# A change to a kernel

A Trainium2 kernel in raw Bass. Each change is traced through the code before it is run; then its result is given, and at the end why.

## The inputs

From the reference program:

~~~python
D_MODEL = 1024
BATCH = 1
SEQ = 128
DEPTH = 2
DEC_BATCH = 1
DEC_SEQ = 512
PAST_LEN = 128
GRID_W = 64
HEAD_DIM = 64
H_A = 4
H_B = 8
H_C = 8
KV_C = 2
NA_KH = 8
NA_KW = 16
ROPE_THETA = 10000.0
N_EXPERTS = 16
N_GROUPS = 4
EXPERTS_PER_GROUP = N_EXPERTS // N_GROUPS
TOP_K = 2
D_EXPERT = 256
Q_BLOCK = 128
N_BRANCH = 3
BRANCH_W = H_B * HEAD_DIM
LN_EPS = 1e-5
RMS_EPS = 1e-6
IN_SPLITS = (2 * H_A * HEAD_DIM, 2 * H_A * HEAD_DIM, H_A * 2 * HEAD_DIM,
             H_B * HEAD_DIM, H_B * HEAD_DIM, H_B * HEAD_DIM,
             H_C * HEAD_DIM, KV_C * HEAD_DIM, KV_C * HEAD_DIM)
V_PIECES = (2, 5, 8)
kernel_name = 'hybrid_diffusion_parallel_mixer_step'
~~~

The reference program's inputs, by name, type and shape:

~~~text
x_prompt: float32 [1, 128, 1024]
x_sample: float32 [1, 512, 1024]
c: float32 [1, 1024]
cache_a_k: float32 [1, 2, 128, 2, 4, 64]
cache_a_v: float32 [1, 2, 128, 4, 128]
cache_b_k: float32 [1, 2, 128, 8, 64]
cache_b_v: float32 [1, 2, 128, 8, 64]
cache_c_k: float32 [1, 2, 128, 2, 64]
cache_c_v: float32 [1, 2, 128, 2, 64]
c_ctx: float32 [1024]
w_mod: float32 [2, 1024, 6144]
b_mod: float32 [2, 6144]
w_in: float32 [2, 1024, 3840]
w_gate: float32 [2, 1024, 3072]
b_gate: float32 [2, 3072]
lam: float32 [2, 4, 64]
a_subln: float32 [2, 128]
rpb: float32 [2, 8, 15, 31]
c_qnorm: float32 [2, 64]
c_knorm: float32 [2, 64]
w_br: float32 [2, 3, 512, 1024]
w_o: float32 [2, 1024, 1024]
ln_g: float32 [2, 2, 1024]
ln_b: float32 [2, 2, 1024]
w_router: float32 [1024, 16]
router_bias: float32 [16]
moe_w1: float32 [2, 16, 1024, 256]
moe_w3: float32 [2, 16, 1024, 256]
moe_w2: float32 [2, 16, 256, 1024]
~~~

## The kernel

This version passes the check below. Parts that the changes do not touch are left out, as marked.

~~~python
import math
import numpy as np
import concourse.bass as bass
from concourse import mybir
from contextlib import ExitStack
D = 1024
KB = D // 128
DEPTH = 2
LAT = 4
NT = LAT + 1
CTX = LAT
TOK = NT * 128
LTOK = LAT * 128
HD = 64
NE = 16
DE = 256
GRID_W, ROWS, NA_KW, NA_KH = 64, 8, 16, 8
GW = GRID_W // LAT
# ... lines 19 to 25 stand in the diff
CHUNKS = {0: (0, 1, 2), 1: (3, 4, 5), 2: (6, 7)}
CHUNK_TYPE = ("q", "k", "v", "q", "k", "v", "q", "kv")
def piece_order():
    order = []
    for cg in MOD_FIRST:
        order += [("mod", cg, 0), ("mod", cg, 1)]
    for br in range(3):
# ... lines 33 to 50 left out
def units(br):
    if br == 0:
        return [("lat", h) for h in range(4)] + [("ctx", 0)]
    return [("lat", h) for h in range(8)] + [("ctx", 0), ("ctx", 1)]
def key_steps(br, u):
# ... lines 56 to 58 left out
    for kt in range(LAT):
        rs = [r for r in range(LAT) if kt in key_tiles(br, r)]
        steps.append((kt, rs[0], rs[-1] + 1))
    return steps
def build_kernel(nc, A, OUT):
# ... lines 64 to 66 left out
    def sb(name, shape):
        return ctx.enter_context(nc.sbuf_tensor(name, shape, f32))
# ... lines 69 to 73 left out
    with ctx:
        ring = sb("ring", [128, SLOTS, PIECE])
        hT = sb("hT", [128, KB, TOK])
        zT = sb("zT", [128, KB, TOK])
        ident = sb("ident", [128, 128])
        sel = sb("sel", [128, 2])
        cosT = sb("cosT", [128, LAT, HD])
        sinT = sb("sinT", [128, LAT, HD])
        mask = sb("mask", [128, LAT, 3 * GW])
        cs = sb("cs", [128, KB, 32])
        half = sb("half", [128, 16])
        wr = sb("wr", [128, KB, NE])
        rbias = sb("rbias", [128, NE])
        eidx = sb("eidx", [128, NE])
        par = sb("par", [128, 48 + 24 + 128 + 64 + 64 + 256 + 2])
        bmod, bgate = par[:, 0:48], par[:, 48:72]
        subln, qnw, knw = par[:, 72:200], par[:, 200:264], par[:, 264:328]
        lam, laminit = par[:, 328:584], par[:, 584:586]
        nlam = sb("nlam", [128, 1])
        modcol = sb("modcol", [128, 48, 2])
        gsm = sb("gsm", [128, 2, 512])
# ... lines 95 to 98 left out
        iota1 = sb("iota1", [128, 128])
        ebase = sb("ebase", [128, 2, NE])
        idx = ctx.enter_context(nc.sbuf_tensor("idx", [128, NE + 1], u32))
        yrow = ctx.enter_context(nc.sbuf_tensor("yrow", [128, 2, NT], u32))
        ovi = ctx.enter_context(nc.sbuf_tensor("ovi", [128, EXTRA + 1], i32))
# ... lines 104 to 112 stand in the diff
        KT = area(2560, 6144).rearrange("p (s t) -> p s t", s=8)
        V = area(8704, 3072).rearrange("p (t e) -> p t e", t=6)
        oT = area(11776, 2560).rearrange("p (b t) -> p b t", b=4)
# ... lines 116 to 125 stand in the diff
        x = area(0, 5120).rearrange("p (t n) -> p t n", t=NT)
        rows = area(5120, 6144).rearrange("p (a n) -> p a n", a=6)
        rowsB = area(22912, 2048).rearrange("p (a n) -> p a n", a=2)
        SH = area(14336, 2048).rearrange("p (v n) -> p v n", v=2)
        SC = area(16384, 2048).rearrange("p (v n) -> p v n", v=2)
        G1 = area(18432, 2048).rearrange("p (v n) -> p v n", v=2)
        h2 = area(20992, 2048).rearrange("p (s n) -> p s n", s=2)
        yg = area(25472, 512)
        route = area(11776, 20 * NT * NE).rearrange("p (a t e) -> p a t e", a=20, t=NT)
        lnst = area(13376, 32)
        wts = area(13408, 2 * NT).rearrange("p (k t) -> p k t", k=2)
        ovf = area(13424, 2 * (EXTRA + 1)).rearrange("p (a j) -> p a j", a=2)
        ovq = area(13472, 6 * 64).rearrange("p (a c) -> p a c", a=6)
        ovt = area(16384, 2 * EXTRA * 64).rearrange("p (a j c) -> p a j c", a=2, j=EXTRA)
        G2 = area(14336, 2048).rearrange("p (v n) -> p v n", v=2)
# ... lines 141 to 143 left out
        ysb = area(18432, 2048).rearrange("p (s n) -> p s n", s=2)
        he = area(23040, 512).rearrange("p (s m t) -> p s m t", s=2, m=2)
        sig = area(23552, 256).rearrange("p (m t) -> p m t", m=2)
        hot = area(23808, 640).bitcast(bf16).rearrange("p (s t n) -> p s t n", s=2, t=NT)
        Y1 = zf.rearrange("p (t n) -> p t n", t=NT)
        Y2 = area(20480, 5120).rearrange("p (t n) -> p t n", t=NT)
        ps = ctx.enter_context(nc.psum_tensor("ps", [128, 8, 512], f32))
        def flat(bank, n):
            return ps[:, bank:bank + 2, :].rearrange("p b n -> p (b n)")[:, 0:n]
# ... lines 153 to 164 left out
        pe_at = sem("diff_out_transposed")
        pe_gate, pe_br, pe_y = sem("gate_ready"), sem("branch_ready"), sem("y_ready")
        pe_rt, pe_h, pe_e = sem("router_ready"), sem("hidden_ready"), sem("expert_ready")
        a_chain, v_chain, g_chain = sem("act_chain"), sem("dve_chain"), sem("pool_chain")
        a_mod, a_hT, a_copy, a_qk = sem("mod_rows_kept"), sem("hT_ready"), sem("unit_copied"), sem("qk_kept")
        a_exp, a_pt, a_oT, a_sg = sem("exp_ready"), sem("probsT_kept"), sem("diff_oT_kept"), sem("sigmoid_ready")
# ... lines 171 to 180 left out
        v_mod, v_unit, v_bias, v_max = sem("mod_columns_ready"), sem("unit_normed"), sem("bias_added"), sem("max_ready")
        v_rinv, v_prow, v_oev, v_anorm = sem("rinv_ready"), sem("probs_normed"), sem("o_kept"), sem("diff_out_normed")
# ... lines 183 to 187 left out
        g_rs, g_mb, g_zero = sem("rstd_ready"), sem("bias_masked"), sem("kT_zeroed")
# ... lines 189 to 192 left out
            def step(self, ins, s, wait=True):
                ins.then_inc(s, 1)
                self.n[s.num] = self.n.get(s.num, 0) + 1
                if wait:
                    self.eng.wait_ge(s, self.n[s.num])
# ... lines 198 to 210 left out
        UN = [(br, i, u) for br in range(3) for i, u in enumerate(units(br))]
        FIRST_UNIT = [0, 5, 15, 25]
        RW = [(g, r) for g in range(len(UN)) for r in range(4)]
        SCORES = [(g, r, m) for g, r in RW for m in range(2 if UN[g][0] == 0 else 1)]
        BIAS = [(g, r) for g, r in RW if UN[g][0] == 1 and UN[g][2][0] == "lat"]
        KS = [(g, j) for g in range(len(UN)) for j in range(len(key_steps(UN[g][0], UN[g][2])))]
        sc_at = {k: i for i, k in enumerate(SCORES)}
        ks_at = {k: i for i, k in enumerate(KS)}
        rw_at = {k: i for i, k in enumerate(RW)}
# ... lines 220 to 226 stand in the diff
            if 0 <= u < len(us) and i < (n or len(key_steps(br, us[u]))):
# ... lines 228 to 234 stand in the diff
            j = i - (4 if UN[SCORES[i][0]][0] == 1 else 2)
# ... lines 236 to 247 stand in the diff
        def further_ranks(ch, j):
            emask, rk = route[:, 12, 0, :], route[:, 13, :, 0]
            col = slice(j, j + 1) if isinstance(j, int) else j
            ch.step(nc.vector.tensor_scalar(emask, ebase[:, 1, :], 3.0, None, ALU.mult), v_chain)
            ch.step(nc.vector.tensor_scalar(emask, emask, ovf[:, 0, col], None, ALU.is_equal), v_chain)
            ch.step(nc.vector.tensor_tensor(route[:, 14], route[:, 9], emask.unsqueeze(1).to_broadcast([128, NT, NE]), ALU.mult), v_chain)
            ch.step(nc.vector.reduce_sum(rk.unsqueeze(2), route[:, 14], axis=AX.X), v_chain)
            ch.step(nc.vector.tensor_scalar(rk, rk, ovf[:, 1, col], None, ALU.subtract), v_chain)
        def norm_stats(ch, t):
# ... lines 257 to 261 left out
            ch.step(nc.vector.tensor_scalar(small[:, 34 + o:35 + o], st[:, 13:14], LN_EPS, None, ALU.add), v_lnv)
# ... lines 263 to 267 left out
        def norm_gain(ch, t, k):
            ch.step(nc.vector.tensor_tensor(x[:, t, :], x[:, t, :], rows[:, 2 + k, :], ALU.mult), v_chain)
            ch.step(nc.vector.tensor_tensor(x[:, t, :], x[:, t, :], rows[:, 4 + k, :], ALU.add), v_x)
# ... lines 271 to 278 left out
        with nc.Block() as block:
# ... lines 280 to 282 left out
            def _(sp):
# ... lines 284 to 288 left out
                for lo in range(NE, NE + EXTRA, NT):
                    n = min(NT, NE + EXTRA - lo)
                    sp.dma_start(A["y_rows"][lo:lo + n], A["x"][0:n]).then_inc(y_init, 16)
# ... lines 292 to 294 left out
            def _(pool):
                nc.gpsimd.memset(half[:], -0.5).then_inc(g_rs, 1)
            @block.scalar
            def _(act):
# ... lines 299 to 301 left out
            def _(dve):
# ... lines 303 to 310 left out
        with nc.Fori(0, DEPTH) as layer:
            with nc.Block() as block:
                @block.sync
                def _(sp):
# ... lines 315 to 332 left out
                def _(pool):
# ... lines 334 to 338 left out
                    for lo, par_ in ((0, 1), (64, 0)):
                        for sl in range(par_, 8, 2):
                            ch.step(nc.gpsimd.memset(KT[lo:lo + 64, sl, 0:640], 0.0), g_zero)
                    def powers(dst, src):
                        ch.step(nc.gpsimd.tensor_tensor(dst, src, half[:, 0:dst.shape[1]], ALU.pow), g_rs)
                    def masked_bias(h):
                        pool.wait_ge(bias_in, 16 * (h + 1))
                        if h >= 2:
                            pool.wait_ge(v_bias, 4 * (h - 1))
                        for g in range(LAT):
                            tiles = key_tiles(1, g)
                            n, u0 = len(tiles), GW * (tiles[0] - g + 1)
                            o = MB[:, h % 2, MB_AT[g]:MB_AT[g] + 128 * n].rearrange("p (k r c) -> p k r c", k=n, r=ROWS)
                            w = WB[:, :, u0:u0 + GW * n].rearrange("p r (k c) -> p k r c", c=GW)
                            m = mask[:, g, u0:u0 + GW * n].rearrange("p (k c) -> p k c", c=GW).unsqueeze(2).to_broadcast([128, n, ROWS, GW])
                            ch.step(nc.gpsimd.tensor_tensor(o, w, m, ALU.add), g_mb)
                    for br in range(3):
                        ns, vw = (8, 512) if br < 2 else (4, 128)
                        if br:
                            pool.wait_ge(pe_pv, last_ks(FIRST_UNIT[br] - 1) + 1)
                        pool.dma_start(KT[:, 0:ns, 640:768], A["cache_kT"][layer, br][:, 0:ns, :]).then_inc(cache_k_in, 16)
# ... lines 360 to 365 stand in the diff
                        for c in CHUNKS[br]:
                            if c in (6, 7):
                                for t in range(NT):
                                    pool.wait_ge(v_sq, 5 + 5 * (c - 6) + t + 1)
                                    nh = 8 if c == 6 else 2
                                    powers(small[:, 8:8 + nh], small[:, 0:nh])
                            i = PU.index((br, c, CTX))
                            typ = CHUNK_TYPE[c]
                            if typ in ("k", "kv"):
# ... lines 375 to 379 left out
                                if typ == "k":
                                    pool.dma_start(OUT[("ak", "bk")[br]][layer], tok[:, q % 2, 0:512]).then_inc(new_k_out, 16)
                                else:
                                    pool.dma_start(OUT["ck"][layer].rearrange("t (h d) -> t h d", h=2),
                                                   tok[:, q % 2, 0:256].rearrange("p (h a d) -> p h a d", h=2, a=2)[:, :, 0, :]).then_inc(new_k_out, 16)
# ... lines 385 to 389 left out
                        n = len(units(br))
                        for ui in range(n + 2):
# ... lines 392 to 394 left out
                            if br == 1 and ui < 7:
                                masked_bias(ui + 1)
                                if ui < 6:
                                    pool.dma_start(WB[:], A["bias"][layer, ui + 2]).then_inc(bias_in, 16)
# ... lines 399 to 435 left out
                def _(pe):
                    piece, owed, waited = [0], [0], set()
                    def take(kind, j=0):
                        i = piece[0] + j
                        assert PIECES[i][0] == kind, (PIECES[i], kind)
                        if i not in waited:
                            waited.add(i)
# ... lines 443 to 454 left out
                    def mod_sum(cg):
# ... lines 456 to 458 left out
                        if cg in MOD_LATER and MOD_LATER.index(cg) in (3, 6):
                            pe.wait_ge(v_oev, FIRST_UNIT[1 if MOD_LATER.index(cg) == 3 else 2])
# ... lines 461 to 493 left out
                    def transpose_unit(q):
# ... lines 495 to 501 left out
                        for b in range(2 if c == 7 else 4):
                            last = nc.tensor.transpose(ps[:, 4 + q % 2, 128 * b:128 * b + 128],
                                                       tok[:, q % 2, 128 * b:128 * b + 128], ident[:])
# ... lines 505 to 532 left out
                    def scores(g, r):
                        br, ui, u = UN[g]
                        for m in range(2 if br == 0 else 1):
                            i = sc_at[(g, r, m)]
                            j = score_before(i)
                            if j is not None:
                                gg, rr, _ = SCORES[j]
                                if (gg, rr) in bias_at:
                                    pe.wait_ge(v_bias, bias_at[(gg, rr)] + 1)
                                else:
                                    pe.wait_ge(a_exp, j + 1)
                            b = score_bank(i)
                            hh = (u[1] if u[0] == "lat" else r + 4 * u[1]) + 4 * m
                            slot = hh if br < 2 else 2 * (hh // 4) + hh % 2
                            t = r if u[0] == "lat" else CTX
                            q = QT[:, hh // 2, 128 * t:128 * t + 128]
                            if u[0] == "ctx":
                                last = nc.tensor.matmul(ps[:, b, 0:128], q, KT[:, slot, 512:640], start=True, stop=True)
# ... lines 551 to 558 stand in the diff
                        i = ks_at[(g, j)]
                        if j == 0:
                            pe.wait_ge(v_prow, 4 * g + 4)
                        if i >= 2:
                            pe.wait_ge(a_pt, i - 1)
                        kt, r0, r1 = key_steps(br, u)[j]
                        for r in range(r0, r1):
                            at = tile_at(br, u, r, kt)
                            last = nc.tensor.transpose(ps[:, 4 + i % 2, 128 * r:128 * r + 128],
                                                       P[:, g % 2, r, 128 * at:128 * at + 128], ident[:])
                        last.then_inc(pe_pt, 1)
                    def mix_values(g, j):
                        br, ui, u = UN[g]
                        i = ks_at[(g, j)]
                        pe.wait_ge(a_pt, i + 1)
                        if j == 0 and g >= 2:
                            pe.wait_ge(v_oev, g - 1)
                            if br == 0:
                                pe.wait_ge(a_oT, g - 1)
                        kt, r0, r1 = key_steps(br, u)[j]
                        n = len(key_steps(br, u))
                        ob = 6 + g % 2
                        if br == 0:
                            for r in range(r0, r1):
                                h = u[1] if u[0] == "lat" else r
                                last = nc.tensor.matmul(ps[:, ob, 128 * r:128 * r + 128], PT[:, i % 3, 128 * r:128 * r + 128],
                                                        V[:, kt, 128 * h:128 * h + 128],
                                                        start=j == 0 and r == 0, stop=j == n - 1, skip_group_check=True)
                        elif u[0] == "ctx":
                            for r in range(4):
                                h = 4 * u[1] + r
                                vh = h if br == 1 else h // 4
                                last = nc.tensor.matmul(ps[64 * (h % 2):64 * (h % 2) + 64, ob, 128 * (r // 2):128 * (r // 2) + 128],
                                                        V[:, kt, 64 * vh:64 * vh + 64], PT[:, i % 3, 128 * r:128 * r + 128],
                                                        start=r < 2, stop=True, skip_group_check=True)
                        else:
                            h = u[1]
                            vh = h if br == 1 else h // 4
                            last = nc.tensor.matmul(ps[64 * (h % 2):64 * (h % 2) + 64, ob, 128 * r0:128 * r1],
                                                    V[:, kt, 64 * vh:64 * vh + 64], PT[:, i % 3, 128 * r0:128 * r1],
                                                    start=j == 0, stop=j == n - 1, skip_group_check=True)
                        last.then_inc(pe_pv, 1)
                    def attend(br):
# ... lines 602 to 604 left out
                        pe.wait_ge(g_zero, 8)
                        pe.wait_ge(cache_k_in, 16 * (br + 1))
                        pe.wait_ge(cache_v_in, 16 * (br + 1))
                        pe.wait_ge(a_mod, n_cg[0])
                        pe.wait_ge(a_gs, n_cg[0] - 4)
# ... lines 610 to 621 stand in the diff
                                                               tok[:, g % 2, 128 * r:128 * r + 128], ident[:])
                                last.then_inc(pe_at, 1)
                    def merge(br):
                        for mg in range(2):
                            for gate, mm_ in ((True, 0), (True, 1), (False, 0), (False, 1), (True, 2), (True, 3), (False, 2), (False, 3)):
                                i = 8 * br + 4 * mg + mm_
                                b = 4 * (i % 2)
                                if gate:
                                    if i >= 2:
                                        pe.wait_ge(a_sg, i - 1)
                                    if i == 8 * br + 1:
                                        pe.wait_ge(v_oev, FIRST_UNIT[br + 1])
# ... lines 634 to 745 left out
                def _(act):
# ... lines 747 to 765 left out
                    def modulate(first, sc, sh):
                        for k in range(KB):
                            act.wait_ge(pe_xT, first + k + 1)
                            b = 2 * (k % 2)
                            for v, (dst, src) in enumerate(((hT[:, k, 0:512], ps[:, b, :]), (hT[:, k, 512:640], ps[:, b + 1, 0:128]))):
                                ch.step(nc.scalar.activation(dst, src, ACT.Identity, scale=modcol[:, sc + k, v:v + 1],
# ... lines 772 to 782 left out
                    def keep_unit(q):
# ... lines 784 to 786 left out
                        src = ps[:, 4 + q % 2, 0:128 * nb].rearrange("p (b t) -> p b t", b=nb)
                        if CHUNK_TYPE[c] == "q":
                            ch.step(nc.scalar.activation(QT[:, :, 128 * t:128 * t + 128], src, ACT.Copy, scale=HD ** -0.5), a_qk)
                        else:
                            for lo in (0, 64):
                                dst = KT[lo:lo + 64, 0:2 * nb, 128 * t:128 * t + 128].rearrange("p (b a) t -> p b a t", a=2)[:, :, lo // 64, :]
                                ch.step(nc.scalar.copy(dst, src[lo:lo + 64]), a_qk)
                    def project(br):
                        for c in CHUNKS[br]:
                            keep_mod(MOD_LATER[c])
                            for t in range(NT):
                                i = PU.index((br, c, t))
                                if i in AU:
                                    act.wait_ge(pe_acc, i + 1)
                                    if CHUNK_TYPE[c] in ("v", "kv"):
                                        if t == CTX and br:
                                            act.wait_ge(new_v_out, 16 * br)
                                        dst, src = (V[:, t, :], ps[:, i % 4, :]) if c < 7 else (V[:, t, 0:128], ps[:, i % 4, 128:256])
                                    else:
                                        q = QU.index(i)
                                        tok_free(q)
                                        dst, src = tok[:, q % 2, :], ps[:, i % 4, :]
                                    ch.step(nc.scalar.copy(dst, src), a_copy)
# ... lines 810 to 815 left out
                    def exps(g, r):
                        br, ui, u = UN[g]
                        w = width(br, u, r)
                        for m in range(2 if br == 0 else 1):
                            i = sc_at[(g, r, m)]
                            act.wait_ge(v_max, i + 1)
                            if m == 0:
                                dst = P[:, g % 2, r, 0:w]
                                if g >= 2:
                                    act.wait_ge(pe_pt, last_ks(g - 2) + 1)
                            else:
                                dst = P1[:, rw_at[(g, r)] % 2, 0:w]
                                if rw_at[(g, r)] >= 2:
                                    act.wait_ge(v_prow, rw_at[(g, r)] - 1)
                            src = dst if (g, r) in bias_at else flat(score_bank(i), w)
                            ch.step(nc.scalar.activation(dst, src, ACT.Exp, bias=nmax[:, i % 16:i % 16 + 1],
                                                         accum_out=rsum[:, i % 16:i % 16 + 1]), a_exp)
                    def keep_probs(g, j):
                        br, ui, u = UN[g]
                        i = ks_at[(g, j)]
                        act.wait_ge(pe_pt, i + 1)
                        if i >= 3:
                            act.wait_ge(pe_pv, i - 2)
                        kt, r0, r1 = key_steps(br, u)[j]
                        ch.step(nc.scalar.copy(PT[:, i % 3, 128 * r0:128 * r1], ps[:, 4 + i % 2, 128 * r0:128 * r1]), a_pt)
                    def attend(br):
# ... lines 842 to 851 stand in the diff
                                    ch.step(nc.scalar.copy(oT[:, g, 0:512], src), a_oT)
                                else:
                                    ch.step(nc.scalar.copy(oT[:, :, 512:640], src.rearrange("p (b t) -> p b t", b=4)), a_oT)
                    for br in range(3):
                        project(br)
                        attend(br)
                        for m in range(KB):
# ... lines 859 to 862 left out
                            ch.step(nc.scalar.activation(sg[br][:, i % 2, :], flat(4 * (i % 2), 640), ACT.Sigmoid,
                                                         bias=bgate[:, i:i + 1]), a_sg)
                    for t in range(NT):
                        scale_tile(act, ch, t, t + 1)
                        if t >= 1:
# ... lines 868 to 871 left out
                            ch.step(nc.scalar.copy(hT[:, :, 128 * keep_h2:128 * keep_h2 + 128], flat(6, 1024).rearrange("p (k t) -> p k t", k=KB)), a_hT)
# ... lines 873 to 875 left out
                    ch.step(nc.scalar.copy(hT[:, :, 128 * CTX:TOK], flat(6, 1024).rearrange("p (k t) -> p k t", k=KB)), a_hT)
                    act.wait_ge(pe_rt, NT)
                    ch.step(nc.scalar.activation(route[:, 0].rearrange("p t e -> p (t e)"), ps[:, 5, 0:NT * NE], ACT.Sigmoid), a_rt)
                    def keep_tokens(e):
# ... lines 880 to 882 left out
                        ch.step(nc.scalar.copy(xgT[:, e % 2].rearrange("p k t -> p (k t)"), flat(2, 1024)), a_xg)
                    def keep_output(e):
# ... lines 885 to 887 left out
                        ch.step(nc.scalar.copy(ysb[:, e % 2, :], flat(4, 1024)), a_y)
# ... lines 889 to 903 left out
                def _(dve):
# ... lines 905 to 908 left out
                    lp = tmpA[:, 0:128].rearrange("p (a n) -> p a n", a=2)
# ... lines 910 to 912 left out
                    ch.step(V_.tensor_tensor(nlam[:], small[:, 3:4], small[:, 2:3], ALU.subtract), v_chain)
                    ch.step(V_.tensor_tensor(nlam[:], nlam[:], laminit[:, 0:1], ALU.subtract), v_chain)
                    ch.step(V_.tensor_scalar(subln, subln, laminit[:, 1:2], None, ALU.mult), v_chain)
                    def mod_columns(cg):
# ... lines 917 to 919 left out
                        b = bmod[:, 4 * cg:4 * cg + 4].unsqueeze(2).to_broadcast([128, 4, 2])
                        scale = cg in (2, 3)
                        ch.step(V_.tensor_tensor(dst, ps[:, 7, 0:8].rearrange("p (b v) -> p b v", v=2), b, ALU.add), v_chain if scale else v_mod)
                        if scale:
                            ch.step(V_.tensor_scalar(dst, dst, 1.0, None, ALU.add), v_mod)
                    for cg in MOD_FIRST:
                        mod_columns(cg)
                    def rope(dst, src, t, nh, s):
                        c = cosT[:, t, :].unsqueeze(1).to_broadcast([128, nh, HD])
                        sn = sinT[:, t, :].rearrange("p (i b) -> p i b", b=2)
                        sp2 = src.rearrange("p h (i b) -> p h i b", b=2)
                        tb = tmpB[:, 0:HD * nh].rearrange("p (h i b) -> p h i b", h=nh, b=2)
                        ch.step(V_.tensor_tensor(dst, src, c, ALU.mult), v_chain)
                        for a in range(2):
                            sa = sn[:, :, a].unsqueeze(1).to_broadcast([128, nh, HD // 2])
                            ch.step(V_.tensor_tensor(tb[:, :, :, a], sp2[:, :, :, 1 - a], sa, ALU.mult), v_chain)
                        ch.step(V_.tensor_tensor(dst, dst, tb.rearrange("p h i b -> p h (i b)"), ALU.add), s)
                    def mean_squares(n, w):
# ... lines 938 to 943 stand in the diff
                        return a
                    def unit(i):
                        br, c, t = PU[i]
                        q = QU.index(i)
                        dve.wait_ge(pe_acc, i + 1)
# ... lines 949 to 953 left out
                        if c in (0, 1):
                            rope(tok[:, q % 2, :].rearrange("p (h d) -> p h d", d=HD), ps[:, i % 4, :].rearrange("p (h d) -> p h d", d=HD), t, 8, v_unit)
                            return
                        nh = 8 if c == 6 else 2
                        w = (qnw if c == 6 else knw).unsqueeze(1).to_broadcast([128, nh, HD])
# ... lines 959 to 965 stand in the diff
                            both = tok[:, q % 2, 0:256].rearrange("p (h a d) -> p h a d", h=2, a=2)
                            dst = both[:, :, 0, :]
                        if t == CTX:
                            ch.step(V_.tensor_tensor(dst, a, w, ALU.mult), v_unit if c == 6 else v_chain)
                        else:
                            ch.step(V_.tensor_tensor(a, a, w, ALU.mult), v_chain)
                            rope(dst, a, t, nh, v_unit if c == 6 else v_chain)
# ... lines 973 to 980 left out
                    def maxima(g, r):
                        br, ui, u = UN[g]
                        w = width(br, u, r)
                        for m in range(2 if br == 0 else 1):
                            i = sc_at[(g, r, m)]
                            dve.wait_ge(pe_score, i + 1)
                            src = flat(score_bank(i), w)
# ... lines 988 to 1015 stand in the diff
                        src = ps[:, 6 + g % 2, :]
# ... lines 1017 to 1041 stand in the diff
                        for m in range(KB):
                            i = 8 * br + m
                            dve.wait_ge(a_sg, i + 1)
                            dve.wait_ge(pe_br, i + 1)
                            src = flat(4 * (i % 2) + 2, 640)
                            if br == 0:
                                ch.step(V_.tensor_tensor(zT[:, m, :], sg[br][:, i % 2, :], src, ALU.mult), v_z)
                            else:
                                ch.step(V_.tensor_tensor(prod[br], sg[br][:, i % 2, :], src, ALU.mult), v_chain)
                                ch.step(V_.tensor_tensor(zT[:, m, :], zT[:, m, :], prod[br], ALU.add), v_z)
                    dve.wait_ge(rows_in, 16)
                    dve.wait_ge(g_in, 16 * 7)
                    for v in range(2):
                        ch.step(V_.tensor_tensor(G1[:, v, :], G1[:, v, :], rows[:, 0, :], ALU.add), v_G)
                    for v in range(2):
                        ch.step(V_.tensor_tensor(SH[:, v, :], SH[:, v, :], rowsB[:, 0, :], ALU.add), v_G)
                        ch.step(V_.scalar_tensor_tensor(SC[:, v, :], SC[:, v, :], 1.0, rowsB[:, 1, :], ALU.add, ALU.add), v_G)
                        ch.step(V_.tensor_tensor(h2[:, v, :], rows[:, 4, :], SC[:, v, :], ALU.mult), v_G)
                        ch.step(V_.tensor_tensor(SH[:, v, :], SH[:, v, :], h2[:, v, :], ALU.add), v_G)
                        ch.step(V_.tensor_tensor(SC[:, v, :], SC[:, v, :], rows[:, 2, :], ALU.mult), v_G)
                    dve.wait_ge(x_in, 16)
                    for t in range(NT):
                        v = int(t == CTX)
                        for n in range(2):
# ... lines 1066 to 1069 left out
                            ch.step(V_.scalar_tensor_tensor(x[:, t, cols], x[:, t, cols], ALPHA, yg, ALU.mult, ALU.add), v_ln)
# ... lines 1071 to 1077 left out
                        ch.step(V_.tensor_tensor(h2[:, t % 2, :], h2[:, t % 2, :], SH[:, v, :], ALU.add), v_h2)
# ... lines 1079 to 1085 left out
                    def wide(a, n):
                        return a.to_broadcast([128, NT, n])
                    score, selv, m_, val, one, two = (plane(k) for k in range(6))
                    op2(selv, score, rbias[:].unsqueeze(1).to_broadcast([128, NT, NE]), ALU.add)
# ... lines 1090 to 1100 left out
                    op2(T[4], T[4], T[5], ALU.add)
                    def first_best(dst, v, idx, n, tmp, top):
                        ch.step(V_.reduce_max(top, v, axis=AX.X), v_chain)
                        op2(tmp, v, wide(top, n), ALU.is_equal)
                        op2(tmp, tmp, idx.unsqueeze(1).to_broadcast([128, NT, n]), ALU.mult)
# ... lines 1106 to 1109 left out
                    ch.step(V_.tensor_scalar(T[1], T[0], -FAR, FAR, ALU.mult, ALU.add), v_chain)
                    m4 = m_.rearrange("p t (g e) -> p t g e", g=4)
                    op2(m4, grp, T[0].unsqueeze(3).to_broadcast([128, NT, 4, 4]), ALU.mult)
                    op2(m4, m4, T[1].unsqueeze(3).to_broadcast([128, NT, 4, 4]), ALU.add)
                    first_best(one, m_, eidx[:], NE, val, top)
                    ch.step(V_.tensor_scalar(val, one, 3 * FAR, None, ALU.mult), v_chain)
                    op2(m_, m_, val, ALU.add)
# ... lines 1117 to 1212 left out
            with nc.If(n_extra > 1):
                with nc.Fori(1, n_extra) as j:
                    with nc.Block() as block:
                        @block.sync
                        def _(sp):
# ... lines 1218 to 1223 left out
                        def _(pool):
# ... lines 1225 to 1230 left out
                        def _(pe):
# ... lines 1232 to 1257 left out
                        def _(act):
                            act.wait_ge(pe_xg, 1)
                            nc.scalar.copy(xgT[:, 0].rearrange("p k t -> p (k t)"), flat(2, 1024)).then_inc(a_xg, 1)
# ... lines 1261 to 1263 left out
                            nc.scalar.copy(ysb[:, 0, :], flat(4, 1024)).then_inc(a_y, 1)
# ... lines 1265 to 1268 left out
                        def _(dve):
# ... lines 1270 to 1281 left out
            with nc.Block() as block:
                @block.gpsimd
                def _(pool):
# ... lines 1285 to 1299 left out
                def _(act):
# ... lines 1301 to 1308 left out
                def _(dve):
# ... lines 1310 to 1325 left out
        with nc.Block() as block:
            @block.sync
            def _(sp):
# ... lines 1329 to 1354 left out
def lay_out(i):
# ... lines 1356 to 1435 left out
    for h in range(8):
        lo = 64 * (h % 2)
# ... lines 1438 to 1476 left out
~~~

## The check

Each version is built for the chip and then run in the instruction-level simulator with its race detector on. The run must end, and the outputs must be finite and agree with the reference within bounds. A version can fail by a data race, a semaphore race, a deadlock, NaN or inf, wrong values, a read of memory that it has not written, or a refusal by the build. The simulator fills memory that was never written with NaN and refuses most reads of bytes that still belong to an earlier tile.

## Change 1, to the kernel above

~~~diff
--- before.py
+++ after.py
@@ -19,7 +19,12 @@
 LN_EPS, RMS_EPS = 1e-5, 1e-6
 ALPHA = (2.0 * DEPTH) ** 0.25
 SLOTS = 6
-LAGS = (1,6,8,14,16)
+AT_FINISH = (1, 1, 1)
+AT_PT = (6, 6, 6)
+AT_PV = (8, 8, 8)
+AT_OUT = (15, 14, 14)
+AT_NORM = (16, 16, 16)
+AT_OT = (17, 16, 16)
 PIECE = 2048
 FAR = -1e30
 MOD_FIRST, MOD_LATER = (0, 1, 2, 3), (4, 5, 6, 7, 8, 9, 10, 11)
@@ -104,9 +109,10 @@
         small_i = sb("small_i", [128, 2])
         nmax = sb("nmax", [128, 16])
         rsum = sb("rsum", [128, 16])
-        rinv = sb("rinv", [128, 16])
+        rinv = sb("rinv", [128, 32])
+        ratio = sb("ratio", [128, 2])
         small = sb("small", [128, 64])
-        R = sb("R", [128, 25984])
+        R = sb("R", [128, 26112])
         def area(start, size):
             return R[:, start:start + size]
         QT = area(0, 2560).rearrange("p (b t) -> p b t", b=4)
@@ -116,10 +122,10 @@
         P = area(14336, 5120).rearrange("p (s r k) -> p s r k", s=2, r=4)
         PT = area(19456, 1536).rearrange("p (s k) -> p s k", s=3)
         P1 = area(20992, 1280).rearrange("p (s k) -> p s k", s=2)
-        MB = area(20992, 2560).rearrange("p (s k) -> p s k", s=2)
-        WB = area(23552, 384).rearrange("p (r u) -> p r u", r=ROWS)
-        tok = area(23936, 1024).rearrange("p (s k) -> p s k", s=2)
-        tmpA, tmpB = area(24960, 512), area(25472, 512)
+        MB = area(20992, 3072).rearrange("p (s k) -> p s k", s=2)
+        WB = area(25088, 384).rearrange("p (r u) -> p r u", r=ROWS)
+        tok = area(24064, 1024).rearrange("p (s k) -> p s k", s=2)
+        tmpA, tmpB = area(25088, 512), area(25600, 512)
         modraw = area(19456, 512)
         sg = [area(a, 1280).rearrange("p (s k) -> p s k", s=2) for a in (14336, 14336, 20992)]
         prod = [area(a, 640) for a in (15616, 15616, 22272)]
@@ -220,7 +226,6 @@
         bias_at = {k: i for i, k in enumerate(BIAS)}
         def last_ks(g):
             return ks_at[(g, len(key_steps(UN[g][0], UN[g][2])) - 1)]
-        AT_FINISH, AT_PT, AT_PV, AT_OUT, AT_OT = LAGS
         def turn(br, s, lag, n=0):
             u, i = divmod(s - lag, 5)
             us = units(br)
@@ -228,7 +233,7 @@
                 return FIRST_UNIT[br] + u, i
             return None
         def slots(br):
-            return 5 * (len(units(br)) - 1) + AT_OT + 1
+            return 5 * (len(units(br)) - 1) + AT_OT[br] + 1
         def score_bank(i):
             return i % 4 if UN[SCORES[i][0]][0] == 1 else 2 * (i % 2)
         def score_before(i):
@@ -236,12 +241,18 @@
             return j if j >= 0 and UN[SCORES[j][0]][0] == UN[SCORES[i][0]][0] else None
         def width(br, u, r):
             return 128 if u[0] == "ctx" else 128 * (len(key_tiles(br, r)) + 1)
+        def cache_first(br, r):
+            return br == 1 and r % 2 == 1
         def tile_at(br, u, r, kt):
             if u[0] == "ctx":
                 return 0
             tiles = key_tiles(br, r)
+            if cache_first(br, r):
+                return 0 if kt == 5 else 1 + kt - tiles[0]
             return len(tiles) if kt == 5 else kt - tiles[0]
-        MB_AT = [0, 256, 640, 1024]
+        MB_AT = [0, 384, 768, 1280]
+        MB_ZERO = (256, 1152)
+        MB_ROW = [0, 256, 768, 1152]
         G_CG = (4, 5, 10, 11)
         COL_CG = [cg for cg in CG_ORDER if cg not in G_CG]
         N_UNITS = len(UN)
@@ -360,6 +371,9 @@
                         pool.dma_start(V[:, 5, 0:vw], A["cache_v"][layer, br][:, 0:vw]).then_inc(cache_v_in, 16)
                         if br == 1:
                             pool.wait_ge(v_prow, 4 * FIRST_UNIT[1])
+                            pool.wait_ge(v_anorm, FIRST_UNIT[1])
+                            for lo in MB_ZERO:
+                                ch.step(nc.gpsimd.memset(MB[:, :, lo:lo + 128], 0.0), g_zero)
                             pool.dma_start(WB[:], A["bias"][layer, 0]).then_inc(bias_in, 16)
                             masked_bias(0)
                             pool.dma_start(WB[:], A["bias"][layer, 1]).then_inc(bias_in, 16)
@@ -551,8 +565,9 @@
                             else:
                                 tiles = key_tiles(br, r)
                                 n = 128 * len(tiles)
-                                nc.tensor.matmul(ps[:, b, 0:n], q, KT[:, slot, 128 * tiles[0]:128 * tiles[0] + n], start=True, stop=True)
-                                last = nc.tensor.matmul(flat(b, n + 128)[:, n:n + 128], q, KT[:, slot, 640:768], start=True, stop=True)
+                                at, c = (128, 0) if cache_first(br, r) else (0, n)
+                                nc.tensor.matmul(ps[:, b, at:at + n], q, KT[:, slot, 128 * tiles[0]:128 * tiles[0] + n], start=True, stop=True)
+                                last = nc.tensor.matmul(flat(b, c + 128)[:, c:c + 128], q, KT[:, slot, 640:768], start=True, stop=True)
                             last.then_inc(pe_score, 1)
                     def transpose_probs(g, j):
                         br, ui, u = UN[g]
@@ -610,12 +625,12 @@
                         for s in range(slots(br)):
                             if turn(br, s, 0, 4):
                                 scores(*turn(br, s, 0, 4))
-                            if turn(br, s, AT_PT):
-                                transpose_probs(*turn(br, s, AT_PT))
-                            if turn(br, s, AT_PV):
-                                mix_values(*turn(br, s, AT_PV))
-                            if br == 0 and turn(br, s, AT_OT, 1):
-                                g, _ = turn(br, s, AT_OT, 1)
+                            if turn(br, s, AT_PT[br]):
+                                transpose_probs(*turn(br, s, AT_PT[br]))
+                            if turn(br, s, AT_PV[br]):
+                                mix_values(*turn(br, s, AT_PV[br]))
+                            if br == 0 and turn(br, s, AT_OT[br], 1):
+                                g, _ = turn(br, s, AT_OT[br], 1)
                                 pe.wait_ge(v_anorm, g + 1)
                                 for r in range(4):
                                     last = nc.tensor.transpose(ps[:, 6 + g % 2, 128 * r:128 * r + 128],
@@ -842,10 +857,10 @@
                         for s in range(slots(br)):
                             if turn(br, s, 0, 4):
                                 exps(*turn(br, s, 0, 4))
-                            if turn(br, s, AT_PT):
-                                keep_probs(*turn(br, s, AT_PT))
-                            if br == 0 and turn(br, s, AT_OT, 1):
-                                g, _ = turn(br, s, AT_OT, 1)
+                            if turn(br, s, AT_PT[br]):
+                                keep_probs(*turn(br, s, AT_PT[br]))
+                            if br == 0 and turn(br, s, AT_OT[br], 1):
+                                g, _ = turn(br, s, AT_OT[br], 1)
                                 act.wait_ge(pe_at, g + 1)
                                 src = ps[:, 6 + g % 2, :]
                                 if g < 4:
@@ -938,6 +953,7 @@
                         ch.step(V_.tensor_tensor(tmpB[:, 0:n * w], tmpA[:, 0:n * w], tmpA[:, 0:n * w], ALU.mult), v_chain)
                         ch.step(V_.reduce_sum(small[:, 0:n], tmpB[:, 0:n * w].rearrange("p (h d) -> p h d", h=n), axis=AX.X), v_chain)
                         ch.step(V_.tensor_scalar(small[:, 0:n], small[:, 0:n], 1.0 / w, RMS_EPS, ALU.mult, ALU.add), v_sq)
+                    def rms_scaled(n, w):
                         dve.wait_ge(g_rs, ch.count(v_sq))
                         a = tmpA[:, 0:n * w].rearrange("p (h d) -> p h d", h=n)
                         ch.step(V_.tensor_tensor(a, a, small[:, 8:8 + n].unsqueeze(2).to_broadcast([128, n, w]), ALU.mult), v_chain)
@@ -959,7 +975,8 @@
                         if c == 7:
                             dve.wait_ge(a_copy, AU.index(i) + 1)
                         ch.step(V_.tensor_copy(tmpA[:, 0:nh * HD], ps[:, i % 4, 0:nh * HD]), v_chain)
-                        a = mean_squares(nh, HD)
+                        mean_squares(nh, HD)
+                        a = rms_scaled(nh, HD)
                         if c == 6:
                             dst = tok[:, q % 2, :].rearrange("p (h d) -> p h d", d=HD)
                         else:
@@ -988,28 +1005,27 @@
                             if (g, r) in bias_at:
                                 dve.wait_ge(g_mb, 4 * (u[1] + 1))
                                 dve.wait_ge(pe_pt, last_ks(g - 2) + 1)
-                                n = w - 128
                                 row = P[:, g % 2, r, 0:w]
-                                ch.step(V_.tensor_tensor(row[:, 0:n], src[:, 0:n], MB[:, u[1] % 2, MB_AT[r]:MB_AT[r] + n], ALU.add), v_chain)
-                                ch.step(V_.tensor_copy(row[:, n:w], src[:, n:w]), v_bias)
+                                ch.step(V_.tensor_tensor(row, src, MB[:, u[1] % 2, MB_ROW[r]:MB_ROW[r] + w], ALU.add), v_bias)
                                 src = row
                             ch.step(V_.tensor_reduce(nmax[:, i % 16:i % 16 + 1], src, axis=AX.X, op=ALU.max, negate=True), v_max)
                     def finish(g, r):
                         br, ui, u = UN[g]
                         w = width(br, u, r)
-                        for m in range(2 if br == 0 else 1):
-                            i = sc_at[(g, r, m)]
+                        row = P[:, g % 2, r, 0:w]
+                        if br == 0:
+                            i = sc_at[(g, r, 0)]
+                            k = r % 2
+                            dve.wait_ge(a_exp, i + 2)
+                            ch.step(V_.reciprocal(rinv[:, i % 32:i % 32 + 2], rsum[:, i % 16:i % 16 + 2]), v_rinv)
+                            ch.step(V_.tensor_scalar(ratio[:, k:k + 1], rinv[:, i % 32 + 1:i % 32 + 2], rsum[:, i % 16:i % 16 + 1], nlam[:],
+                                                     ALU.mult, ALU.mult), v_chain)
+                            ch.step(V_.scalar_tensor_tensor(row, P1[:, rw_at[(g, r)] % 2, 0:w], ratio[:, k:k + 1], row, ALU.mult, ALU.add), v_prow)
+                        else:
+                            i = sc_at[(g, r, 0)]
                             dve.wait_ge(a_exp, i + 1)
-                            ch.step(V_.reciprocal(rinv[:, i % 16:i % 16 + 1], rsum[:, i % 16:i % 16 + 1]), v_rinv)
-                        if br == 0:
-                            p1 = P1[:, rw_at[(g, r)] % 2, 0:w]
-                            r1 = rinv[:, i % 16:i % 16 + 1]
-                            r0 = rinv[:, (i - 1) % 16:(i - 1) % 16 + 1]
-                            ch.step(V_.tensor_scalar(p1, p1, r1, nlam[:], ALU.mult, ALU.mult), v_chain)
-                            ch.step(V_.scalar_tensor_tensor(P[:, g % 2, r, 0:w], P[:, g % 2, r, 0:w], r0, p1, ALU.mult, ALU.add), v_prow)
-                        else:
-                            row = P[:, g % 2, r, 0:w]
-                            ch.step(V_.tensor_scalar(row, row, rinv[:, i % 16:i % 16 + 1], None, ALU.mult), v_prow)
+                            ch.step(V_.reciprocal(rinv[:, i % 32:i % 32 + 1], rsum[:, i % 16:i % 16 + 1]), v_rinv)
+                            ch.step(V_.tensor_scalar(row, row, rinv[:, i % 32:i % 32 + 1], None, ALU.mult), v_prow)
                     def output(g):
                         br, ui, u = UN[g]
                         dve.wait_ge(pe_pv, last_ks(g) + 1)
@@ -1017,25 +1033,31 @@
                         if br == 0:
                             if g == 0:
                                 dve.wait_ge(new_k_out, 16)
-                            ch.step(V_.tensor_copy(tmpA[:], src), v_oev)
-                            a = mean_squares(4, 128)
-                            if g >= 2:
-                                dve.wait_ge(pe_at, g - 1)
-                            ch.step(V_.tensor_tensor(tok[:, g % 2, :].rearrange("p (h d) -> p h d", h=4), a,
-                                                     subln.unsqueeze(1).to_broadcast([128, 4, 128]), ALU.mult), v_anorm)
+                            r0 = rinv[:, 8 * (g % 4):8 * (g % 4) + 8].rearrange("p (r m) -> p r m", m=2)[:, :, 0:1]
+                            ch.step(V_.tensor_tensor(tmpA.rearrange("p (r n) -> p r n", r=4), src.rearrange("p (r n) -> p r n", r=4),
+                                                     r0.to_broadcast([128, 4, 128]), ALU.mult), v_oev)
+                            mean_squares(4, 128)
                         elif u[0] == "lat":
                             lo = 64 * (u[1] % 2)
                             ch.step(V_.tensor_copy(oT[lo:lo + 64, u[1] // 2, 0:512], src[lo:lo + 64, :]), v_oev)
                         else:
                             ch.step(V_.tensor_copy(oT[:, 2 * u[1]:2 * u[1] + 2, 512:640], src[:, 0:256].rearrange("p (b t) -> p b t", b=2)), v_oev)
+                    def norm_output(g):
+                        a = rms_scaled(4, 128)
+                        if g >= 2:
+                            dve.wait_ge(pe_at, g - 1)
+                        ch.step(V_.tensor_tensor(tok[:, g % 2, :].rearrange("p (h d) -> p h d", h=4), a,
+                                                 subln.unsqueeze(1).to_broadcast([128, 4, 128]), ALU.mult), v_anorm)
                     def attend(br):
                         for s in range(slots(br)):
                             if turn(br, s, 0, 4):
                                 maxima(*turn(br, s, 0, 4))
-                            if turn(br, s, AT_FINISH, 4):
-                                finish(*turn(br, s, AT_FINISH, 4))
-                            if turn(br, s, AT_OUT, 1):
-                                output(turn(br, s, AT_OUT, 1)[0])
+                            if turn(br, s, AT_FINISH[br], 4):
+                                finish(*turn(br, s, AT_FINISH[br], 4))
+                            if turn(br, s, AT_OUT[br], 1):
+                                output(turn(br, s, AT_OUT[br], 1)[0])
+                            if br == 0 and turn(br, s, AT_NORM[br], 1):
+                                norm_output(turn(br, s, AT_NORM[br], 1)[0])
                     for br in range(3):
                         project(br)
                         attend(br)
~~~

### Trace

1. Hunks in order.
   - LAGS becomes per-branch tables. Branch 0 output is at 15, the new norm at 16, the oT transpose at 17. Branches 1 and 2 keep 1, 6, 8, 14, 16.
   - `rinv` grows to 32 columns, `ratio` [128,2] is new, `R` grows to 26112.
   - `MB` widens to 3072, `WB` moves to 25088, `tok` to 24064, `tmpA`/`tmpB` to 25088/25600.
   - `slots`, `cache_first`, `tile_at`, `MB_AT`, `MB_ZERO`, `MB_ROW` change.
   - Pool: a new wait on `v_anorm` and two memsets counted on `g_zero`.
   - PE: branch 1 odd rows put cache scores first.
   - PE and ACT loops index the lags by branch.
   - DVE: `mean_squares` is split into itself and `rms_scaled`; `maxima` uses one add; `finish` folds r0 out; `output` multiplies by r0; `norm_output` is separate.

2. Space. `R` grows 512 bytes per partition, `rinv` 64, `ratio` 8. The printed large tensors: R 104448, ring 49152, hT and zT 40960, total 194560. Smaller printed ones (ident, tables, mask 3072, gsm 4096, par 2344 and so on) add about 15000, giving about 209600. The Trainium skill gives roughly 208 KiB usable, 212992 bytes. Lines 95 to 98 and others are left out, so the total cannot be formed; a growth of 584 bytes gives no shown refusal.

3. Layout of R. MB is 20992..24064, tok 24064..25088, tmpA 25088..25600, tmpB 25600..26112, which is R's end. WB is 25088..25472 and lies inside tmpA. Does a bias load meet a tmpA access? The first load follows `pool.wait_ge(v_anorm, FIRST_UNIT[1])`, 5. The fifth `v_anorm` increment is the `norm_output(4)` instruction, which is the last reader of `a` in tmpA for branch 0.
   In branch 1 the printed DVE code does not touch tmpA: `unit` copies into tmpA only for c = 6 or 7, and rope's temporary is tmpB. Lines 949 to 953 are left out.

4. The other end of that overlap: branch 2 writes tmpA in `unit`. The last WB load is head 7, issued at ui = 5; `masked_bias(7)` waits `bias_in` 128 and adds four to `g_mb`. DVE's maxima for head 7 wait `g_mb` 32, before any branch 2 projection on the same queue, and each pool step is waited for. Both the load and the reads of WB are ordered before the tmpA write.

5. Does the pool's new wait make a cycle? It waits for DVE's five norms in branch 0, which need `g_rs` from `powers`. The pool's branch 0 unit loop runs earlier in its program; its lines 392 to 394 are left out, but the number and order of `v_sq` increments are unchanged. Nothing printed in branch 0 needs the pool's branch 1 instructions, so no cycle appears.

6. MB contents. Key tiles per row are 2, 3, 3, 2. Row 0 reads 0..384: bias 0..256, zero 256..384. Row 1 reads 256..768: zero, then bias 384..768. Row 2 reads 768..1280: bias to 1152, zero to 1280. Row 3 reads 1152..1536: zero, then bias 1280..1536. Slot stride is 3072/2 = 1536. Every byte is written, and the bias writes miss the zeros.

7. Memset ordering. Slot 0's zero columns lie over P1 (20992..22272). P1's last reads are the `v_prow` instructions; the pool waits for 20 of them. The pool then waits on its own `g_zero`, so `g_mb` 4 implies the zeros landed. PE asks `g_zero` 8: the eight KT memsets come first and each is waited for, so increments 9 and 10 cannot stand in for one of them. How semaphores are cleared between layers is left out.

8. Branch 1 scores. For row 1, n = 384: keys go to columns 128..512, cache to 0..128; row 3 uses 128..384 and 0..128. All stay in one 2 KiB bank. Both matmuls use start=True, which clears bits and not data, and neither accumulates. `tile_at` gives 0 for kt 5 and 1 + kt - tiles[0] otherwise, matching that order. Even rows are unchanged.

9. `maxima`: `row, src, MB[...]` has one PSUM input, widths w on all three. The removed copy carried `v_bias`; the add now carries it and is the sole PSUM reader, so PE's bank reuse wait still covers the read. MB reuse waits `v_bias` 4*(h-1), as before.

10. `finish`, branch 0. Index i = 8g+2r is even, so `i % 16 + 2` and `i % 32 + 2` stay in range. The wait `a_exp, i + 2` covers both exps. ratio = r1 * s0 * nlam, row = P0 + ratio*P1; times r0 later gives r0*P0 + nlam*r1*P1, since r0*s0 = 1. Both pointer scalars are fp32. Each step waits before the next, which the skill's warning about same-engine read-after-write demands.
    Can ACT overwrite `rsum` before the new read? Score i+16 needs its `v_max`, issued on DVE nine slots after that finish. Closed.

11. `output`: r0 is `rinv[:, 8*(g%4) ...]`, m = 0, columns 8(g%4)+2r, exactly what finish wrote. Its overwrite is at slot 5(g+4)+1 = 5g+21, after 5g+15. The PSUM columns 128r are per query tile for a latent head, or per head for the context, and rinv's r follows both. Scaling precedes the squares, so the epsilon acts on the same quantity.

12. The split norm. Between slot 5g+15 and 5g+16 DVE runs only maxima and finish, which leave tmpA, tmpB and small alone. `ch.count(v_sq)` is unchanged there, so the wait count is g+1's own. The next mean_squares is at 5g+20. The `new_k_out` wait stays, ahead of the tok write; `pe_at` g-1 still guards tok reuse.

13. Slots by hand. g = 0: output 15, norm 16, PE transposes 17, mix of g = 2 at 18 after `v_oev` 1 and `a_oT` 1. Middle g = 2: 25, 26, 27, next mix at 28. g = 4: 35, 36, 37; slots(0) = 20+17+1 = 38, so 37 runs. PE at 17 waits for DVE's 16, which needs only PE scores already issued; mix at 18 needs ACT's slot 17, which needs PE's 17. No cycle, and bank 6+g%2 is read before each overwrite.

14. Later overlaps. rowsB (22912..24960) now covers MB's tail and most of tok; yg covers part of tmpA as well as tmpB. The loading waits are left out, but rowsB already covered all of the old tok, and tmpA and yg are used by DVE in the printed lines.

15. Weighing: no printed line gives a failure. The riskiest new access is the bias load into WB over tmpA, closed by `pool.wait_ge(v_anorm, FIRST_UNIT[1])` at the front and DVE's `g_mb` wait at the back. Residual risk is in hidden waits and the unsummed space. The forecast is a pass.

Verdict before the run: it passes the check (chance of passing: 86 in 100).

### Result

The version passed the check.

## Why change 1 passed

A near version deadlocked:

~~~text
DeadlockException: Deadlock detected!
simulate(): machine quiescent with 44 timeline(s) still parked — deadlock:
  core 0 I-1116: parked on SemWait { wait: SyncWait { sync_type: semaphore, id: 140, ant_name: Some("exp_ready"), wait_mode: sem_ge_imm, wait_value: Some(17), wait_reg: None }, receive_overhead_ns: 29 }
  core 0 I-344: parked on SemWait { wait: SyncWait { sync_type: semaphore, id: 184, ant_name: Some("squares_summed"), wait_mode: sem_ge_imm, wait_value: Some(1), wait_reg: None }, receive_overhead_ns: 35 }
[cut]
~~~

From that version to this one (the hunks that bear on the fault; 6 others are left out):

~~~diff
--- before.py
+++ after.py
@@ -21,9 +21,9 @@
 SLOTS = 6
 AT_FINISH = (1, 1, 1)
-AT_PT = (7, 6, 6)
-AT_PV = (9, 8, 8)
-AT_OUT = (16, 14, 14)
-AT_NORM = (17, 16, 16)
-AT_OT = (18, 16, 16)
+AT_PT = (6, 6, 6)
+AT_PV = (8, 8, 8)
+AT_OUT = (15, 14, 14)
+AT_NORM = (16, 16, 16)
+AT_OT = (17, 16, 16)
 PIECE = 2048
 FAR = -1e30
~~~

The tightest place is the reuse of a probability slot in `P` by unit 2 of branch 0. ACT's `exps(2, 0)`, slot 10, runs `act.wait_ge(pe_pt, last_ks(g - 2) + 1)`. Unit 0 has five key steps (four printed by the `LAT` loop, the cache step inferred), so this is `pe_pt` 5. PE signals it in `transpose_probs(0, 4)`, at slot `AT_PT[0]` + 4. With 6 that is slot 10. PE's scores there are i = 16 and 17, which wait for `a_exp` 15 and 16, given by unit 1, so PE reaches the transpose and ACT proceeds.

With 7 the transpose moves to slot 11, behind `scores(2, 1)`. Its first score, i = 18, has j = 16 and waits for `a_exp` 17, the exp that ACT cannot start. PE and ACT wait on each other. The message fits: a wait on "exp_ready" at 17, and "squares_summed" at 1 never met because DVE, likely held in `maxima(2, 1)`, never gets to `output(0)`. The waits do not name their engines. The printed code gives PE for the first: ACT's own wait on `a_exp` for 17, in `ch.step`, comes behind the exp that it cannot start. The lines that declare "squares_summed" and wait for 1 on it are left out, so its match to `v_sq` is inferred.

The rule comes from the code: the last transpose of g-2 must stand in PE's order before a score that needs the blocked exp. The former `LAGS` also held 6. The new output, norm and transpose at 15, 16 and 17 add no such cycle.

On a chip. No chip run of this version is shown, and a pass in the simulator leaves that open.

The trace in hindsight. Steps 3 to 12 close the layout, bias and norm risks. The place that binds `AT_PT` was not examined.
Step 13, "needs only PE scores already issued", is false: `output(0)` in DVE's slot 15 also waits for `pe_pv` 5, and `finish` for `a_exp`; `a_exp` from unit 2 on hangs on `pe_pt`.
Step 2, "mask 3072", is false: `GW` is 16, so 4 x 48 floats take 768 bytes. The printed small tensors, `ovi` apart, sum to 13168 bytes, not "about 15000".
Steps 2, 3, 5, 7 and 14 leaned on left-out lines. The pass settles the space; the pool's `v_anorm` wait and the overlaps it settles for the simulator only.

To carry over. When stage lags of a software pipeline change, find for each buffer-reuse wait the slot where its signal is issued, and check that no earlier instruction in that engine's order waits on the blocked stage; here `pe_pt` for `exps` allows `AT_PT[0]` 6 but not 7.
